# A change to a kernel

A Trainium2 kernel in Tile. Each change is traced through the code before it is run; then its result is given, and at the end why.

## The inputs

From the reference program:

~~~python
D_MODEL = 1024
BATCH = 1
SEQ = 1024
DEPTH = 2
DEC_BATCH = 1
DEC_SEQ = 64
PAST_LEN = 256
CHUNK = 64
N_META = 16
MIX_W = D_MODEL
CONV_W = MIX_W // 4
CONV_K = 3
MLA_HEADS = 8
QK_NOPE = 64
QK_ROPE = 32
V_DIM = 64
MLA_W = MLA_HEADS * V_DIM
Q_LORA = 256
KV_LORA = 128
RWKV_HEAD = 64
RWKV_W = MIX_W - CONV_W - MLA_W
RWKV_HEADS = RWKV_W // RWKV_HEAD
DECAY_LORA = 64
ICLR_LORA = 64
SHIFT_W = 3 * RWKV_W + DECAY_LORA + ICLR_LORA
IN_SPLITS = (CONV_W, CONV_W, CONV_W, CONV_W, Q_LORA, KV_LORA, QK_ROPE, MLA_W, SHIFT_W, RWKV_W)
IN_TOTAL = sum(IN_SPLITS)
IN_OFFSETS = tuple(np.cumsum(IN_SPLITS)[:-1].tolist())
RWKV_OFFSETS = (RWKV_W, 2 * RWKV_W, 3 * RWKV_W, 3 * RWKV_W + DECAY_LORA)
ROPE_BASE = 10000.0
RMS_EPS = 1e-6
GN_EPS = 64e-5
QBLOCK = 128
NEG = -1e30
FAR_CHUNK = 2 ** 30
kernel_name = 'hybrid_conv_mla_rwkv7_stream_step'
~~~

The reference program's inputs, by name, type and shape:

~~~text
x_prompt: float32 [1, 1024, 1024]
x_sample: float32 [1, 64, 1024]
cache_ckv: float32 [2, 1, 256, 128]
cache_krope: float32 [2, 1, 256, 32]
state_conv: float32 [2, 1, 2, 256]
state_shift: float32 [2, 1, 896]
state_wkv: float32 [2, 1, 4, 64, 64]
meta_tokens: float32 [16, 1024]
norm_g: float32 [2, 1024]
w_in: float32 [2, 1024, 3104]
conv_w: float32 [2, 3, 256]
q_norm_g: float32 [2, 256]
w_uq: float32 [2, 256, 768]
kv_norm_g: float32 [2, 128]
w_ukv: float32 [2, 128, 1024]
shift_mu: float32 [2, 896]
decay_w0: float32 [2, 256]
decay_w2: float32 [2, 64, 256]
iclr_a0: float32 [2, 256]
iclr_a2: float32 [2, 64, 256]
key_kk: float32 [2, 256]
key_ka: float32 [2, 256]
bonus_rk: float32 [2, 256]
lnx_w: float32 [2, 256]
lnx_b: float32 [2, 256]
w_out: float32 [2, 1024, 1024]
final_g: float32 [1024]
~~~

## The kernel

This version passes the check below. Parts that the changes do not touch are left out, as marked.

~~~python
from contextlib import ExitStack
import numpy as np
import concourse.bacc as bacc
import concourse.bass as bass
import concourse.tile as tile
from concourse import mybir
from concourse.bass_utils import run_bass_kernel_spmd
F32 = mybir.dt.float32
F32R = mybir.dt.float32r
I32 = mybir.dt.int32
BF16 = mybir.dt.bfloat16
AF = mybir.ActivationFunctionType
ALU = mybir.AluOpType
AX = mybir.AxisListType
DEPTH = 2
# ... lines 16 to 19 left out
DEC = 64
# ... lines 21 to 27 left out
GN = 384
GROUPS = ((0, 336), (336, 384), (720, 384))
# ... lines 30 to 32 left out
BLK = 16
SLOTS = {"x1": (T, 8), "x2": (T, 8), "w": (T, 5), "raw": (1024, 1), "z": (TP, 14), "tp": (TP, 4)}
# ... lines 35 to 61 left out
C_ID, C_BO, C_TRI, C_TRI0, C_X1, C_X2, C_BLK, NCST = 0, 128, 256, 384, 512, 640, 768, 832
# ... lines 63 to 72 left out
class Meter:
# ... lines 74 to 76 left out
        self.seen, self.rings, self.small = {}, {}, False
# ... lines 78 to 105 left out
    def note(self, eng, op, args, kw):
# ... lines 107 to 113 left out
        if eng == "tensor":
# ... lines 115 to 121 left out
            small = l.dtype == F32 and min(size(l), l.shape[0]) == 64
# ... lines 123 to 148 left out
    def last(self, name):
# ... lines 150 to 161 left out
class Net:
    def __init__(self, ctx, tc, nc, I, O, depth):
        self.tc, self.nc, self.I, self.O, self.depth = tc, Meter(nc), I, O, depth
        self.n = 0
        pool = lambda **k: ctx.enter_context(tc.tile_pool(**k))
        self.cp = pool(name="cp", bufs=1)
# ... lines 168 to 172 left out
    def S(self, tag, s, dt=F32):
        w, bufs = SLOTS[tag]
        return self.nc.take(tag, self.sp.tile([128, w], dt, tag=tag, name=self.nm(s), bufs=bufs), bufs)
    def small(self, s, shape, dt=F32, bufs=1, tag=None):
        return self.nc.take(tag or s, self.sp.tile(shape, dt, tag=tag or s, name=self.nm(s), bufs=bufs), bufs)
# ... lines 178 to 247 left out
    def mm(self, out, lhs, rhs, start, stop, group=True):
        self.nc.tensor.matmul(out, lhs, rhs, start=start, stop=stop, skip_group_check=not group)
        self.pump()
    def tr(self, out, src, ident):
        self.nc.tensor.transpose(out, src, ident)
        self.pump()
    def consts(self):
        nc, I = self.nc, self.I
# ... lines 256 to 265 left out
    def c(self, a, n):
        return self.cst[:, a:a + n]
    def params(self, l):
        nc, I = self.nc, self.I
# ... lines 270 to 275 left out
    def lora_weights(self, l):
        nc, I = self.nc, self.I
# ... lines 278 to 285 left out
        nc.scalar.activation(out, ps, AF.Ln, scale=scale, bias=eps)
        nc.scalar.activation(out, out, AF.Exp, scale=-0.5)
    def sigmoid(self, out, src, scale=1.0, nbias=None):
        nc = self.nc
        kw = {} if nbias is None else {"bias": nbias}
        nc.scalar.activation(out, src, AF.Exp, scale=-scale, **kw)
        nc.scalar.activation(out, out, AF.Ln, bias=1.0)
        nc.scalar.activation(out, out, AF.Exp, scale=-1.0)
# ... lines 294 to 297 left out
    def rms_inv(self, tiles, width):
        nc = self.nc
        rs = self.S("tp", "rs")
        for a, n in GROUPS:
            ps = self.psp("ssq")
            q = [self.tmp("sq")[:, :n] for _ in tiles]
# ... lines 304 to 321 left out
        ps = self.psp("ssq")
# ... lines 323 to 331 left out
    def norm(self, out, src, g, b=0, eng=None):
# ... lines 333 to 367 left out
        ps = self.psp("prj")
# ... lines 369 to 380 left out
    def inproj(self, l, h, ms, begin=None, ready=None):
        nc, I, O = self.nc, self.I, self.O
# ... lines 383 to 386 left out
        w, xs = {}, {}
# ... lines 388 to 429 left out
    def inproj_rest(self, l, h):
        nc, I, O = self.nc, self.I, self.O
        gs = list(enumerate(GROUPS))
# ... lines 433 to 443 left out
        rs = self.rms_inv(cq, 256)
        for m in range(2):
            nc.vector.scalar_tensor_tensor(out=cq[m][:, :T], in0=cq[m][:, :T], scalar=self.p(P_QG + m),
                                           in1=rs[:, :T], op0=ALU.mult, op1=ALU.mult)
        self.cq = cq
        rs = self.rms_inv([ckv], 128)
        nc.vector.scalar_tensor_tensor(out=ckv[:, :T], in0=ckv[:, :T], scalar=self.p(P_KVG), in1=rs[:, :T],
                                       op0=ALU.mult, op1=ALU.mult)
# ... lines 452 to 454 left out
        shared, krt = self.S("tp", "kr", F32R), self.S("tp", "krt")
        kr = shared.bitcast(F32)
        for g, (a, n) in gs:
            ps = self.psp("prj")
            for k in range(KT):
                for i in (0, 1) if k == 0 else (1, 0):
                    o, m = ((ps, w[:, k].rearrange("p i c -> p (i c)")), (ps[:64], w[:, k, 0]))[i]
                    self.mm(o[:, :n], m, h[i][k][:, a:a + n], start=k == i == 0, stop=k == KT - 1 and i == 0)
            t, r = krt[:64, a:a + n], kr[:32, a:a + n]
            nc.scalar.activation(t, ps[64:128, :n], AF.Copy)
            nc.vector.tensor_tensor(out=t, in0=ps[:64, :n], in1=t, op=ALU.add)
            self.norm(t, t, g, eng=nc.gpsimd)
            for o, b, e in ((r, 0, 64), (t[0:32], 32, 96)):
                nc.vector.scalar_tensor_tensor(out=o, in0=t[b:b + 32], scalar=1.0 / SCALE,
                                               in1=self.rot[e:e + 32, a:a + n], op0=ALU.mult, op1=ALU.mult)
            nc.vector.tensor_tensor(out=r, in0=r, in1=t[0:32], op=ALU.add)
# ... lines 471 to 473 left out
        nc.sync.dma_start(krc, I["krc"][l])
# ... lines 475 to 478 left out
        for m in range(2):
            xin, u, cv = self.S("tp", "xin"), self.S("tp", "u"), self.S("tp", "cv")
            w = next(self.cols)
            for g, (a, n) in gs:
                nc.scalar.activation(xin[:, a:a + n], self.project(w, h, g)[:, :n], AF.Copy)
# ... lines 484 to 489 left out
            for g, (a, n) in gs:
                ps = self.project(w, h, g)
                for b, e, s in ((a, min(a + n, DEC), 2), (max(a, DEC), a + n, 4)):
                    if e > b:
                        nc.vector.tensor_tensor(out=u[:, b + s:e + s], in0=ps[:, b - a:e - a], in1=xin[:, b:e],
                                                op=ALU.mult)
                yield
            for i, s in enumerate((64, 66 + NMETA + SEQ)):
                nc.sync.dma_start(O["conv"][l, m, i], u[:, s:s + 2])
            for b, e, s in ((0, DEC, 0), (DEC, T, 2)):
                nc.scalar.activation(cv[:, b:e], u[:, b + s:e + s], AF.Copy, scale=self.p(P_CW + 3 * m))
                for j in (1, 2):
                    nc.vector.scalar_tensor_tensor(out=cv[:, b:e], in0=u[:, b + s + j:e + s + j],
                                                   scalar=self.p(P_CW + 3 * m + j), in1=cv[:, b:e],
                                                   op0=ALU.mult, op1=ALU.add)
            for g, (a, n) in gs:
                self.norm(cv[:, a:a + n], cv[:, a:a + n], g, eng=nc.gpsimd)
            w = next(self.cols)
            for g, (a, n) in gs:
                nc.vector.tensor_tensor(out=cv[:, a:a + n], in0=self.project(w, h, g)[:, :n], in1=cv[:, a:a + n],
                                        op=ALU.mult)
                yield
            w = next(self.cols)
            for g, (a, n) in gs:
                t = xin[:, a:a + n]
                self.silu(t, self.project(w, h, g)[:, :n], g)
                nc.vector.tensor_tensor(out=cv[:, a:a + n], in0=cv[:, a:a + n], in1=t, op=ALU.mult)
# ... lines 517 to 519 left out
    def key_tiles(self):
        self.kc = self.S("z", "kc", F32R)[:, :4 * PAST].rearrange("p (j i n) -> p j i n", j=2, i=2)
        self.ka = [[self.S("z", "ka", F32R) for _ in range(2)] for _ in range(2)]
    def value_tiles(self):
        vt = [self.S("x1", "v") for _ in range(2)]
# ... lines 525 to 527 left out
    def attn_shared(self, g):
        nc = self.nc
        for i in range(2):
            for j in range(2):
# ... lines 532 to 536 left out
                nc.scalar.activation(d[64:96], x, AF.Copy)
                nc.vector.tensor_copy(d[96:128], x)
    def attn_load(self, l, pr):
        nc, I = self.nc, self.I
        u = self.small("u", [128, 512], tag=("tri", "lora")[pr % 2])
        w = {"cc": u[:, 0:256], "uk": u[:, 256:384], "uv": u[:, 384:512]}
        nc.sync.dma_start(w["uk"], I["w_uk"][l, :, 128 * pr:128 * (pr + 1)])
        nc.sync.dma_start(w["cc"], I["ckvc"][l])
        nc.sync.dma_start(w["uv"], I["w_uv"][l, :, 128 * pr:128 * (pr + 1)])
        return w
    def attn_load_uq(self, l, pr):
        raw, t = self.S("raw", "uq")[:, 0:512], self.S("w", "uq", F32R)
        self.nc.sync.dma_start(raw, self.I["w_uq"][l, pr])
        self.halves(t[:, 0:512], t[:, 512:1024], raw)
        return t[:, 0:512], t[:, 512:1024]
    def attn_keys(self, w, g):
        a, n = (0, PAST) if g is None else GROUPS[g]
        ps = self.psa("upk", "sc")
        self.mm(ps[:, :n], w["uk"], w["cc"] if g is None else self.ckv[:, a:a + n], start=True, stop=True)
# ... lines 556 to 558 left out
    def attn_values(self, w, b, m):
        cc, ckv = w["cc"], self.ckv
        src = [cc[:, 0:128], cc[:, 128:256], ckv[:, 0:PAD0], ckv[:, DEC:PAD0]]
        src += [ckv[:, PAD0 + 128 * j:PAD0 + 128 * (j + 1)] for j in range(8)]
        ps = self.psa("val", "sc")
        n = src[b].shape[1]
        for i in range(m):
            self.mm(ps[:n, 128 * i:128 * (i + 1)], src[b + i], w["uv"], start=True, stop=True)
        self.evict(self.vs(b, m)[:n], ps[:n, :128 * m])
    def evict(self, out, ps):
        nc = self.nc
        if nc.free["scalar"] < nc.free["vector"] + LEAN:
            nc.scalar.activation(out, ps, AF.Copy)
        else:
            nc.vector.tensor_copy(out, ps)
    def cq_tiles(self):
        self.cqs = [self.S("x1", "cqhi", F32R) for _ in range(2)], [self.S("z", "cqlo", F32R) for _ in range(2)]
# ... lines 576 to 579 left out
    def queries(self, w, q0, n):
        nc, (wh, wl), (ch, cl) = self.nc, w["uq"], self.cqs
        if n > 256:
            hi, lo = (self.S("w", "qa", F32R)[:, :2 * n].rearrange("p (j n) -> p j n", j=2) for _ in range(2))
            v = [self.psa("upq", "sc")[:, :n].unsqueeze(1) for _ in range(2)]
        else:
            hi, lo = self.S("w", "qa", F32R)[:, :1024].rearrange("p (i j n) -> i p j n", i=2, j=2)
            ps = self.psa("upq", "sc").rearrange("p (j n) -> p j n", j=2)
            v = [ps[:, j:j + 1] for j in range(2)]
        for j in range(2):
            for k in range(2):
                c, t = slice(128 * (2 * k + j), 128 * (2 * k + j + 1)), slice(q0, q0 + n)
                for i, (a, b) in enumerate(((wh, ch), (wh, cl), (wl, ch))):
                    self.mm(v[j][:, 0, :], a[:, c], b[k][:, t], start=k == i == 0, stop=k == 1 and i == 2)
        for d, h, x in [(ps, hi, lo)] if n <= 256 else [(v[j], hi[:, j:j + 1], lo[:, j:j + 1]) for j in range(2)]:
            j = d.shape[1]
            t = self.tmp("qt")[:, :j * n].rearrange("p (j n) -> p j n", j=j)
            nc.vector.tensor_tensor(out=t, in0=d, in1=self.rot[:, q0:q0 + n].unsqueeze(1).to_broadcast([128, j, n]), op=ALU.mult)
            nc.scalar.activation(h, t, AF.Copy)
            nc.gpsimd.tensor_tensor(out=x, in0=t, in1=h.bitcast(F32), op=ALU.subtract)
        return hi, lo
    def score(self, ps, q, k, start, stop):
        for i, (a, b) in enumerate(((q[0], k[0]), (q[0], k[1]), (q[1], k[0]))):
            self.mm(ps, a, b, start=start and i == 0, stop=stop and i == 2)
    def attention(self, l):
# ... lines 605 to 608 left out
        at = {x: n for n, x in enumerate(steps)}
        qa, keyed, valued, pt, turned, gates = {}, set(), set(), {}, [], {}
        count = {"scored": 0, "begun": 0, "p": 0, "out": 0, "jobs": 0}
        reached = lambda what, x: (lambda: count[what] >= x)
        def prepare():
# ... lines 614 to 616 left out
            for pr in range(4):
# ... lines 618 to 627 left out
                for g in (None, 0, 1, 2):
                    if pr == 0:
                        self.attn_shared(g)
                    yield reached("scored", at[pr, -1, 0]), w["uk"], w["cc"], "sc"
                    self.attn_keys(w, g)
                    keyed.add((pr, g))
# ... lines 634 to 641 left out
                for x in ((0, 2), (2, 1), (3, 1), (4, 4), (8, 4)):
                    yield reached("out", 5 * pr), w["uv"], "sc"
                    self.attn_values(w, *x)
                    valued.add((pr, x[0]))
                self.valued = pr == 3
                for u in (1, 2, 3):
                    yield (reached("begun", at[pr, u - 1, 0]),)
# ... lines 649 to 651 left out
                if pr < 3:
                    yield (reached("begun", at[pr, 3, 0]),)
                    w = self.attn_load(l, pr + 1)
                    w["uq"] = self.attn_load_uq(l, pr + 1)
        def scores():
            for pr, u, j in steps:
# ... lines 658 to 662 left out
                st = self.small("st", [128, 16], bufs=4)
                out = []
                for i in blocks:
# ... lines 666 to 676 left out
                    for c, (b, e) in enumerate(zip(cuts, cuts[1:])):
                        tag = "sc" if e - b > NMETA else "tr"
# ... lines 679 to 683 left out
                        if u < 0:
                            self.mm(ps[:m, :n], self.hide[:, :m], self.hide[:, 192:192 + n], start=True, stop=False)
                            self.score(ps[:m, 0:PAST], q, [self.kc[:, j, x, :] for x in range(2)], False, False)
                            self.score(ps[:m, PAST:n], q, [x[:, 0:PAD0] for x in ka], False, True)
                        else:
                            last = c == npc - 1
                            self.score(ps[:, :e - b], q, [x[:, DEC + b:DEC + e] for x in ka], True, not last)
                            if last:
                                self.mm(ps[:, e - b - 64:e - b], self.hide[:, 0:128], self.hide[:, 128:192], start=False, stop=True)
                        nc.vector.tensor_reduce(out=nm[:, c:c + 1], in_=ps[:m, :e - b], op=ALU.max, axis=AX.X, negate=True)
# ... lines 694 to 696 left out
                    else:
                        nc.vector.tensor_reduce(out=mi, in_=nm, op=ALU.min, axis=AX.X)
                    p = self.S("x2", "p")[:m]
                    for c, (b, e, ps) in enumerate(pcs):
                        nc.scalar.activation(p[:, b:e], ps[:m, :e - b], AF.Exp, bias=mi, accum_out=sm[:, c:c + 1])
                    if npc > 1:
                        nc.vector.tensor_reduce(out=den, in_=sm[:, :npc], op=ALU.add, axis=AX.X)
                    nc.vector.reciprocal(den, den)
                    if nc.free["gpsimd"] + 1.2e-3 * n + POOL < nc.free["vector"]:
                        nc.gpsimd.tensor_tensor(out=p[:, :n], in0=p[:, :n], in1=den.to_broadcast([m, n]), op=ALU.mult)
                    else:
                        nc.vector.tensor_scalar(p[:, :n], p[:, :n], den, None, op0=ALU.mult)
# ... lines 709 to 719 left out
        def transpose():
            for pr, u in units:
                yield (reached("scored", at[pr, u, 1] + 1),)
                ps2 = [pt[pr, u, j] for j in range(2)]
                q0, n = span(u)
                gates[pr, u] = self.small("gt", [128, 256], bufs=2)
                nc.sync.dma_start(gates[pr, u][:, :n], self.gd[2 + pr, :, q0:q0 + n])
                for js in jobs(u):
                    key = lambda b: (0, 128, PAST)[b] if u < 0 else 0 if b == 3 else NMETA + 128 * (b - 4)
                    yield lambda: len(turned) - count["jobs"] < JOBS, *ps2[0], *ps2[1], "tr"
                    ps = self.psa("tr", "tr")
                    for b, k, c, m, o, _, _ in js:
                        for j, p in enumerate(ps2):
                            for i, x in enumerate(p):
                                if o <= 128 * i:
                                    w, d = x.shape[0], c + j * m + 128 * i - o
                                    self.tr(ps[:k, d:d + w], x[:, key(b):key(b) + k], self.c(C_ID, w)[:w])
                    k, e = js[0][1], max(x[2] + 2 * x[3] for x in js)
                    t = self.small("pt", [128, 512], bufs=JOBS)[:k, :e]
                    self.evict(t, ps[:k, :e])
                    turned.append(t)
                count["p"] -= len(ps2[0]) + len(ps2[1])
        def outputs():
            for pr, u in units:
                todo, po = jobs(u), None
                while todo:
                    size = -(-len(todo) // -(-len(todo) // BATCH))
                    batch, todo = todo[:size], todo[size:]
                    blocks = [b for js in batch for b, *_ in js]
                    yield (lambda: len(turned) >= count["jobs"] + size and all((pr, 4 * (b // 4) if b > 3 else 0 if b < 2 else b) in valued for b in blocks),)
                    ts = turned[count["jobs"]:count["jobs"] + size]
                    yield *ts, *(self.v[b][:k] for js in batch for b, k, *_ in js), *(() if po else ("po",))
                    po = po or self.ps("po", "po")
                    for t, js in zip(ts, batch):
                        for b, k, c, m, o, start, stop in js:
                            for j in range(2):
                                r = slice(64 * j, 64 * j + 64)
                                self.mm(po[r, o:o + m], self.v[b][:k, r], t[:, c + j * m:c + (j + 1) * m], start=start, stop=stop)
                    count["jobs"] += size
                q0, n = span(u)
                yo = self.small("yo", [128, 256], bufs=2)
                nc.vector.tensor_tensor(out=yo[:, :n], in0=po[:, :n], in1=gates[pr, u][:, :n], op=ALU.mult)
                nc.sync.dma_start(self.yd[4 + pr, :, q0:q0 + n], yo[:, :n])
                count["out"] += 1
# ... lines 764 to 770 stand in the diff
                if i:
                    yield (lambda: i - 1 in begun,)
                yield (lambda: {6, p[1], 2 + p[1], 4 + p[1]} <= self.have,)
                yield from self.rwkv_prep(l, i, *p)
                made[i] = self.made
            self.prepped = True
        def scan():
            for i, p in enumerate(parts):
                yield (lambda: i in made,)
                begun.add(i)
                yield from self.rwkv_scan(l, i, *p, *made[i])
                done[i] = self.scanned
        def finish():
            for i, p in enumerate(parts):
# ... lines 785 to 790 stand in the diff
        nc, I, O = self.nc, self.I, self.O
        tag = self.rwkv_tag(i)
        S = lambda s: self.S(tag, s)
        gc = slice(GN * g, GN * (g + 1))
        lora = self.small("lora", [128, 512])[:, :GN]
        nc.sync.dma_start(lora, self.zd[6, :, gc])
        wl = lora[0:64]
        self.sigmoid(wl, wl, 2.0)
        nc.vector.tensor_scalar(wl, wl, 2.0, -1.0, op0=ALU.mult, op1=ALU.add)
        wr = S("wr")
        r, k, v = (wr[:, GN * x:GN * (x + 1)] for x in range(3))
        for x, m in ((k, 2), (r, 0), (v, 4)):
            nc.sync.dma_start(x, self.zd[m + hp, :, gc])
# ... lines 804 to 821 stand in the diff
                    start=True, stop=True)
        nc.vector.tensor_tensor(out=bb.rearrange("p (t f) -> p t f", f=128),
                                in0=ps[:, :GN].rearrange("p (t f) -> p t f", f=128),
                                in1=self.w0b[:, hc].unsqueeze(1).to_broadcast([128, 3, 128]), op=ALU.add)
        self.sigmoid(bb, bb)
        ps = rp("icl")
# ... lines 828 to 835 stand in the diff
        nc.vector.tensor_scalar(rn, ps[:, :GN], 1e-24, None, op0=ALU.max)
        nc.scalar.activation(rn, rn, AF.Ln)
        nc.scalar.activation(rn, rn, AF.Exp, scale=-0.5)
        nc.vector.scalar_tensor_tensor(out=kk, in0=k, scalar=self.p(P_KK + hp), in1=rn, op0=ALU.mult, op1=ALU.mult)
        yield bb, "rw"
        ps = rp("cum")
        for t in range(3):
            tri = self.c(C_TRI0 if g == 0 and t == 0 else C_TRI, 128)
            self.mm(ps[:, 128 * t:128 * (t + 1)], bb[:, 128 * t:128 * (t + 1)], tri, start=True, stop=True)
        nc.scalar.activation(e1, ps[:, :GN], AF.Exp)
# ... lines 846 to 890 stand in the diff
        scr = nc.dram_tensor(f"tri{l}_{g}_{hp}", (3, 6, 8, BLK, BLK), F32).ap()
        nc.sync.dma_start(scr[0].rearrange("t b r k -> (b r) t k"), dg)
# ... lines 893 to 909 stand in the diff
            nc.vector.tensor_tensor(out=tm[:, :n, n + 1:], in0=up[:, :n, n:n + 1].to_broadcast(o), in1=up[:, n:n + 1, n + 1:].to_broadcast(o),
                            op=ALU.mult)
            nc.vector.tensor_tensor(out=up[:, :n, n + 1:], in0=up[:, :n, n + 1:], in1=tm[:, :n, n + 1:], op=ALU.add)
        nc.gpsimd.memset(tri[:, 0].rearrange("p r k -> p (r k)")[:, 0:BLK * BLK:BLK + 1], 1.0)
# ... lines 914 to 920 stand in the diff
        for y, d in ((1, dq), (2, dt)):
# ... lines 922 to 928 stand in the diff
            o = ps[:, :GN].rearrange("p (t n) -> p t n", n=64)
            for t in range(6):
                for c in range(2):
                    self.mm(o[cr(c), t, :], lhs[cr(c), t, :], rhs[cr(c), t, :], start=True, stop=True)
            return o
        mk = lambda i: self.lev[:, i].unsqueeze(1).to_broadcast([128, 6, 64])
        o = prod(A, Tm)
        nc.scalar.activation(Pm, o, AF.Copy)
        yield Pm, "rw"
        oq, ot = prod(Pm, Q), prod(Q, Pm)
        nc.vector.copy_predicated(Q, mk(0), oq)
        nc.vector.copy_predicated(Tm, mk(1), ot)
        yield Q, Tm, "rw"
        lo, hi = slice(0, 32), slice(32, 64)
        rows = lambda c, x: slice(64 * c + x.start, 64 * c + x.stop)
        def block(dst, r, cc, lhs, lc, rhs, k):
            ps = rp("inv")
            o = ps[:, :GN].rearrange("p (t n) -> p t n", n=64)
            for t in range(6):
                for c in range(2):
                    self.mm(o[rows(c, r), t, cc], lhs[rows(c, k), t, lc], rhs[rows(c, k), t, cc], start=True, stop=True)
            nc.scalar.activation(dst[rows(0, r), :, cc], o[rows(0, r), :, cc], AF.Copy)
            nc.vector.tensor_copy(dst[rows(1, r), :, cc], o[rows(1, r), :, cc])
# ... lines 952 to 1012 stand in the diff
                    nc.vector.tensor_scalar(dst[b, b], ps[b, b], dc[b, ci:ci + 1], None, op0=ALU.mult)
                else:
                    nc.vector.scalar_tensor_tensor(out=dst[b, b], in0=ps[b, b], scalar=dc[b, ci:ci + 1], in1=sd[b, b],
                                                   op0=ALU.mult, op1=ALU.add)
# ... lines 1017 to 1048 stand in the diff
        nc.vector.tensor_tensor(out=v6(y), in0=v6(y), in1=b6(1), op=ALU.mult)
        yield y, "rs"
        ps = self.ps("ym", "rs")
        for t in range(3):
            self.tr(ps[:, 128 * t:128 * (t + 1)], y[:, 128 * t:128 * (t + 1)], self.c(C_ID, 128))
        y = fm
        yield (ps,)
        nc.scalar.activation(y, ps[:, :GN], AF.Identity, scale=self.p(P_LW + hp), bias=self.p(P_LB + hp))
        nc.gpsimd.tensor_tensor(out=y, in0=y, in1=bon, op=ALU.add)
        gate = sq
        a, n = GROUPS[g]
        for b, e, s in (((0, PAD0, 0), (PAD0, n, PAD1 - PAD0)) if g == 0 else ((0, n, 0),)):
            nc.sync.dma_start(gate[:, b + s:e + s], self.gd[hp, :, a + b:a + e])
            nc.gpsimd.tensor_tensor(out=y[:, b + s:e + s], in0=y[:, b + s:e + s], in1=gate[:, b + s:e + s], op=ALU.mult)
            nc.sync.dma_start(self.yd[2 + hp, :, a + b:a + e], y[:, b + s:e + s])
    def mix(self, main, side, streams, fill):
        self.solo = self.prepped = self.projected = self.valued = self.queried = self.halved = False
        self.scored = self.steps = self.spent = 0
        streams = [[(), q] for q in streams]
        early = streams[ORDER.index("prepare")]
# ... lines 1069 to 1075 left out
    def half_weight(self, l, m, i):
        raw, t = self.S("raw", "wraw")[:, 0:512], self.S("w", "wo", F32R)
        hi, lo = t[:, 0:512], t[:, 512:1024]
        self.nc.sync.dma_start(raw, self.I["w_out"][l, m, :, 512 * i:512 * (i + 1)])
        self.halves(hi, lo, raw)
        return hi, lo
    def outproj_first(self, l, xres):
# ... lines 1083 to 1086 left out
        for k, (s, t) in enumerate((("tp", "tp"), ("tp", "tp"), ("x1", "x1"), ("x1", "x1"))):
            hi.append(self.S(s, "yhi", F32R))
            lo.append(self.S(t, "ylo", F32R))
            raw = self.S("z", "yraw")[:, :T]
# ... lines 1091 to 1094 left out
        def load(m):
            if m:
                ws[m] = self.half_weight(l, m, 0)
            self.xn.append(self.S("z", "xn"))
            nc.sync.dma_start(self.xn[m][:, :T], xres[m])
        slot = lambda m: m < 4 or m < 6 and self.halved or m == 6 and self.valued or self.queried
        for m in range(KT):
# ... lines 1102 to 1107 left out
            for a, n in GROUPS:
                yield wl, hi[0][:, a:a + n], lo[0][:, a:a + n], "fill", lambda: m < HOLD or self.scored >= HELD
                ps = self.psa("prj", "fill") if self.racing else self.psp("prj")
                for k in range(4):
                    c = slice(128 * k, 128 * (k + 1))
                    for i, (w, x) in enumerate(((wh, hi), (wh, lo), (wl, hi))):
                        if k or i:
                            yield hi[k][:, a:a + n], lo[k][:, a:a + n]
                        self.mm(ps[:, :n], w[:, c], x[k][:, a:a + n], start=k == i == 0, stop=k == 3 and i == 2)
                x = self.xn[m][:, a:a + n]
                nc.vector.tensor_tensor(out=x, in0=ps[:, :n], in1=x, op=ALU.add)
    def outproj(self, l, h):
        nc, xn = self.nc, self.xn
        hi, lo = [self.S("z", "yhi", F32R) for _ in range(4)], [self.S("tp" if k else "z", "ylo", F32R) for k in range(4)]
# ... lines 1122 to 1127 left out
        acc = self.S("z", "acc")
        ws = {}
        def part(m, g, a, n):
            ps = self.psp("prj")
            wh, wl = ws[m]
            for k in range(4):
                c = slice(128 * k, 128 * (k + 1))
                for i, (w, x) in enumerate(((wh, hi), (wh, lo), (wl, hi))):
                    self.mm(ps[:, :n], w[:, c], x[k][:, a:a + n], start=k == i == 0, stop=k == 3 and i == 2)
            x = xn[m][:, a:a + n]
            nc.vector.tensor_tensor(out=x, in0=ps[:, :n], in1=x, op=ALU.add)
# ... lines 1139 to 1141 left out
            if not h and m in SHARED:
                nc.scalar.activation(x, x, AF.Copy, scale=self.p(P_FG + m))
# ... lines 1144 to 1161 left out
    def output(self, x, acc, a, n):
        nc, per = self.nc, min(4, T // n)
        r = acc[:, a:a + n]
        for b in range(0, KT, per):
            ks = range(b, min(b + per, KT))
            out = self.S(("x1", "x2")[b // per % 2], "out")[:, :len(ks) * n].rearrange("p (k n) -> p k n", n=n)
            for k in ks:
                c, o = x[k][:, a:a + n], out[:, k - b, :]
                if k in SHARED:
                    nc.gpsimd.tensor_tensor(out=o, in0=c, in1=r, op=ALU.mult)
                else:
                    nc.vector.scalar_tensor_tensor(out=o, in0=c, scalar=self.p(P_FG + k), in1=r, op0=ALU.mult, op1=ALU.mult)
            nc.sync.dma_start(self.O["y"][b:b + len(ks), :, a:a + n].rearrange("k p n -> p k n"), out)
    def run(self):
        nc, I, O, tc = self.nc, self.I, self.O, self.tc
        nc.scalar.preload_act_table_set("natural_log_exp_and_others")
        x = [self.S("z", "x") for _ in range(KT)]
        acc = self.S("z", "acc")
        self.ones = self.cp.tile([128, 128], F32, name="ones")
        nc.vector.memset(self.ones, 1.0)
        self.eps = self.cp.tile([128, 2], F32, name="eps")
        nc.vector.memset(self.eps[:, 0:1], RMS_EPS)
        nc.vector.memset(self.eps[:, 1:2], GN_EPS)
        def load(g):
            a, n = GROUPS[g]
            for k in range(KT):
                nc.sync.dma_start(x[k][:, a:a + n], I["x"][k, :, a:a + n])
        self.params(0)
        self.cols = self.columns(0)
        next(self.cols)
        load(0)
# ... lines 1193 to 1198 stand in the diff
        h = parts()
        for l in range(self.depth):
            self.yd = nc.dram_tensor(f"yd{l}", (KT, 128, T), F32).ap()
            self.gd = nc.dram_tensor(f"gd{l}", (6, 128, T), F32).ap()
            self.zd = nc.dram_tensor(f"zd{l}", (7, 128, TP), F32).ap()
            self.rs = self.S("w", "rs")
            def begin(g):
                if l == 0:
                    for k in range(KT):
                        self.scaled(h, x[k], k, g)
                    for k in range(KT):
                        self.sumsq(acc, x[k], k, GROUPS[g])
            self.have = set()
            self.inproj(l, h, MIXED[:EARLY], begin, lambda g: self.inv(self.rs, acc, GROUPS[g]))
            self.mix(self.inproj_rest(l, h), self.rwkv(l), self.attention(l), self.outproj_first(l, xres))
            last = l == self.depth - 1
            if not last:
                self.params(l + 1)
                self.lora_weights(l + 1)
                h = parts()
            x, acc = self.outproj(l, None if last else h)
            if not last:
# ... lines 1221 to 1225 left out
def build(tc, nc, I, O, depth=DEPTH):
    with ExitStack() as ctx:
        Net(ctx, tc, nc, I, O, depth).run()
def constants():
# ... lines 1230 to 1247 left out
    cst[:, C_ID:C_ID + 128] = np.eye(128)
    same = (i[:, None] // 64) == (i[None, :] // 64)
# ... lines 1250 to 1254 left out
    up, upi = f[:, None] < n[None, :], f[:, None] <= n[None, :]
    blk = (f[:, None] // BLK) == (n[None, :] // BLK)
    cst[:, C_X1:C_X1 + 64] = up & blk
    cst[:, C_X1 + 64:C_X1 + 128] = upi
    cst[:, C_X2:C_X2 + 64] = up
    cst[:, C_X2 + 64:C_X2 + 128] = upi
    cst[:, C_BLK:C_BLK + 64] = blk
    lev = np.zeros((128, 2, 64), np.int32)
    rb, cb = f[:, None] // BLK, n[None, :] // BLK
# ... lines 1264 to 1266 left out
def pack(a):
    g = {k: np.asarray(v) for k, v in a.items()}
    L = DEPTH
    x = np.concatenate([g["x_sample"][0], g["meta_tokens"], g["x_prompt"][0]], 0)
    cw, ql, kvl, rw = 256, 256, 128, 256
# ... lines 1272 to 1277 left out
    def tiles(w, starts, n=128):
# ... lines 1279 to 1283 left out
    swap = np.concatenate([np.arange(16, 32), np.arange(0, 16)])
    wkr = w_in[:, :, kr:kr + 32]
    wkr = np.concatenate([wkr, wkr[:, :, swap]], 2)
    uq = g["w_uq"].reshape(L, 256, HEADS, NOPE + ROPE)
    rope = uq[..., NOPE:]
    uq = np.concatenate([uq, rope[..., swap]], 3).reshape(L, 2, 128, 4, 2, 128)
# ... lines 1290 to 1292 left out
    fm = lambda v: v.reshape(L, -1, 128).transpose(0, 2, 1)
# ... lines 1294 to 1296 left out
    par = np.concatenate([fm(g["norm_g"]), fm(g["q_norm_g"]), fm(g["kv_norm_g"]), fm(g["shift_mu"]),
                          fm(g["state_shift"][:, 0]), fm(g["iclr_a0"]), fm(g["key_kk"]), fm(g["key_ka"]),
                          fm(g["bonus_rk"]), fm(g["lnx_w"]), fm(g["lnx_b"]), cwt, cst, fg], 2)
    zero = np.zeros_like(g["decay_w2"])
    out = {
# ... lines 1302 to 1307 left out
        "wkv": g["state_wkv"][:, 0].transpose(0, 1, 3, 2).reshape(L, 2, 128, 64),
# ... lines 1309 to 1311 left out
OUTS = {"y": (KT, 128, T), "ckv": (DEPTH, 128, T), "kr": (DEPTH, ROPE, T), "conv": (DEPTH, 2, 2, 128, 2),
        "shift": (DEPTH, 128, 7, 2), "wkv": (DEPTH, 2, 2, 128, 64)}
def unpack(r):
# ... lines 1315 to 1319 left out
    wkv = r["wkv"].reshape(DEPTH, 2, 4, 64, 64).transpose(0, 1, 2, 4, 3)
    return tuple(cc(o) for o in (
        y[PAD0:][None], y[:DEC][None],
        ckv[:, :, DEC:], kr[:, :, DEC:], conv[:, 1][:, None], shift[:, 0][:, None], wkv[:, 0][:, None],
        ckv[:, :, :DEC], kr[:, :, :DEC], conv[:, 0][:, None], shift[:, 1][:, None], wkv[:, 1][:, None]))
def kernel(**inputs):
    arrays = pack(inputs)
    nc = bacc.Bacc("TRN2", target_bir_lowering=False, num_devices=1, dynamic_dma_scratch_size=1024)
    I = {k: nc.dram_tensor(k, v.shape, mybir.dt.from_np(v.dtype), kind="ExternalInput").ap() for k, v in arrays.items()}
    O = {k: nc.dram_tensor("o_" + k, s, F32, kind="ExternalOutput").ap() for k, s in OUTS.items()}
    with tile.TileContext(nc) as tc:
        build(tc, nc, I, O)
    r = run_bass_kernel_spmd(nc, [arrays], core_ids=[0])
    return unpack({k: np.asarray(r.results[0]["o_" + k]) for k in OUTS})
~~~

## The check

Each version is built for the chip and then run in the instruction-level simulator with its race detector on. The run must end, and the outputs must be finite and agree with the reference within bounds. A version can fail by a data race, a semaphore race, a deadlock, NaN or inf, wrong values, a read of memory that it has not written, or a refusal by the build. The simulator fills memory that was never written with NaN and refuses most reads of bytes that still belong to an earlier tile. Tile gives a tile its slot at its first write; tiles of one tag take their slots in the order in which the code first writes them, while other ready work may be reordered; a deadlock over slots is found when the kernel is built.

## Change 1, to the kernel above

~~~diff
--- before.py
+++ after.py
@@ -764,7 +764,6 @@
         return [locals()[x]() for x in ORDER]
     def rwkv(self, l):
         parts = [(g, hp) for hp in range(2) for g in range(3)]
-        self.state = [None, None]
         made, begun, done = {}, set(), {}
         def prep():
             for i, p in enumerate(parts):
@@ -785,6 +784,9 @@
                 yield (lambda: i in done and ("gate", p[1]) in self.have,)
                 yield from self.rwkv_finish(l, *p, *done[i])
         return [finish(), scan(), prep()]
+    def state_tile(self):
+        self.turns_of_state += 1
+        return self.states[self.turns_of_state % len(self.states)]
     def rwkv_tag(self, i):
         return "z"
     def rwkv_prep(self, l, i, g, hp):
@@ -804,18 +806,22 @@
         yield lora, k, "rw"
         rp = lambda s: self.ps(s, "rw")
         hc = slice(128 * hp, 128 * hp + 128)
-        wa, wb = S("wa"), S("wb")
-        e1, e2, a = (wa[:, GN * x:GN * (x + 1)] for x in range(3))
-        ar = wb[:, 0:2 * GN].rearrange("p (i t) -> p i t", i=2)
-        kk, rn, bb = wb[:, 0:GN], wb[:, GN:2 * GN], wb[:, 2 * GN:3 * GN]
+        wa, wq, wx = S("wa"), S("wq"), S("wx")
+        third = lambda w, x: w[:, GN * x:GN * (x + 1)]
+        e1, e2, a = (third(wa, x) for x in range(3))
+        kk, rn, bb = third(wq, 0), third(wq, 1), third(wx, 2)
         ch = lambda x: x.rearrange("p (c t) -> p c t", t=64)
-        wt = S("wt")
-        tm = [wt[:, GN * i:GN * (i + 1)] for i in range(3)]
-        def turned(d, src):
+        pair = lambda x: x.rearrange("p (t c n) -> p t c n", c=2, n=64)
+        cs = lambda t, c: slice(128 * t + 64 * c, 128 * t + 64 * c + 64)
+        cr = lambda c: slice(64 * c, 64 * c + 64)
+        def turned(src):
             ps = rp("tm")
             for t in range(3):
-                self.tr(ps[:, 128 * t:128 * (t + 1)], src[:, 128 * t:128 * (t + 1)], self.c(C_ID, 128))
-            nc.scalar.activation(d, ps[:, :GN], AF.Copy)
+                self.tr(ps[:, 128 * t:128 * (t + 1)], src(t), self.c(C_ID, 128))
+            return ps[:, :GN].rearrange("p (t f) -> p t f", f=128)
+        def spread(dst, ps, swap):
+            for x in range(2):
+                self.evict(dst[cr(x)].rearrange("p (t c f) -> p t c f", t=3, c=2)[:, :, 1 - x if swap else x, :], ps[cr(x)])
         ps = rp("ldp")
         for t in range(3):
             self.mm(ps[:, 128 * t:128 * (t + 1)], lora[:, 128 * t:128 * (t + 1)], self.w2[:, hc],
@@ -828,8 +834,6 @@
         self.mm(ps[:, :GN], self.w2[:, 256 + 128 * hp:384 + 128 * hp], lora, start=True, stop=True)
         nc.scalar.activation(kk, k, AF.Square, scale=self.p(P_KK + hp))
         self.sigmoid(a, ps[:, :GN], nbias=self.na0[:, hp:hp + 1])
-        yield bb, "rw"
-        turned(tm[0], v)
         yield kk, "rw"
         ps = rp("kkn")
         self.mm(ps[:, :GN], self.c(C_BO, 128), kk, start=True, stop=True)
@@ -846,45 +850,49 @@
         nc.scalar.activation(e2, ps[:, :GN], AF.Exp, scale=-1.0)
         dc = self.small("dc", [128, 6], bufs=2)
         nc.gpsimd.tensor_copy(dc, ch(e1)[:, :, 63])
+        wb, wt = S("wb"), S("wt")
+        ar = wb.rearrange("p (t s n) -> p t s n", t=3, n=64)
+        kb, at = wt[:, 0:768], third(wt, 2).rearrange("p (t f) -> p t f", t=3)
+        kb6 = kb.rearrange("p (c f) -> p c f", f=128)
         yield a, kk, e2
-        nc.vector.tensor_tensor(out=bb, in0=kk, in1=a, op=ALU.mult)
-        nc.vector.tensor_tensor(out=bb, in0=bb, in1=e2, op=ALU.mult)
-        nc.vector.scalar_tensor_tensor(out=ch(kk)[:, :, 1:64], in0=ch(kk)[:, :, 1:64], scalar=-1.0, in1=ch(e1)[:, :, 0:63],
-                                       op0=ALU.mult, op1=ALU.mult)
-        nc.vector.tensor_scalar(ch(kk)[:, :, 0:1], ch(kk)[:, :, 0:1], -1.0, None, op0=ALU.mult)
-        nc.gpsimd.tensor_tensor(out=rn, in0=r, in1=e1, op=ALU.mult)
+        nc.vector.tensor_tensor(out=rn, in0=kk, in1=a, op=ALU.mult)
+        for c in range(2):
+            nc.vector.tensor_tensor(out=pair(bb)[:, :, 1 - c, :], in0=pair(rn)[:, :, c, :], in1=pair(e2)[:, :, c, :], op=ALU.mult)
+            nc.vector.scalar_tensor_tensor(out=ar[:, :, 1 - c, 1:64], in0=pair(kk)[:, :, c, 1:64], scalar=-1.0, in1=pair(e1)[:, :, c, 0:63],
+                                           op0=ALU.mult, op1=ALU.mult)
+            nc.vector.tensor_scalar(ar[:, :, 1 - c, 0:1], pair(kk)[:, :, c, 0:1], -1.0, None, op0=ALU.mult)
+        nc.gpsimd.tensor_tensor(out=ar[:, :, 2:6:3, :], in0=pair(r), in1=pair(e1), op=ALU.mult)
         nc.vector.tensor_scalar(a, a, self.p(P_KA + hp), self.oka[:, hp:hp + 1], op0=ALU.mult, op1=ALU.add)
         nc.gpsimd.tensor_tensor(out=k, in0=k, in1=a, op=ALU.mult)
         nc.vector.scalar_tensor_tensor(out=r, in0=r, scalar=self.p(P_RK + hp), in1=k, op0=ALU.mult, op1=ALU.mult)
         kt = a
         nc.vector.tensor_tensor(out=kt, in0=k, in1=e2, op=ALU.mult)
         yield bb, "rw"
-        turned(tm[1], bb)
+        spread(kb, turned(lambda t: bb[:, 128 * t:128 * (t + 1)]), True)
         yield kt, "rw"
-        turned(tm[2], kt)
-        vT, bT, kT = (d.rearrange("p (t f) -> p t f", t=3) for d in tm)
-        yield tm[2], rn, "rw"
-        wq, wx, wi = S("wq"), S("wx"), wa
+        spread(kb, turned(lambda t: kt[:, 128 * t:128 * (t + 1)]), False)
+        yield ar[:, :, 2:6:3, :], "rw"
+        wi = wa
         v4 = lambda x, n: x.rearrange("p (j t n) -> p j t n", j=2, n=n)
         X1, X2 = v4(wq[:, 0:768], 128), v4(wx[:, 0:768], 128)
         AV = v4(wq[:, 768:1152], 64)
-        A, Tm, Pm = (v4(wi[:, GN * i:GN * (i + 1)], 64) for i in range(3))
+        A, Tm, Pm = (v4(third(wi, i), 64) for i in range(3))
         quad = [(t, c) for t in range(3) for c in range(2)]
-        cs = lambda t, c: slice(128 * t + 64 * c, 128 * t + 64 * c + 64)
-        cr = lambda c: slice(64 * c, 64 * c + 64)
         msk = lambda x, n: self.c(x, n).unsqueeze(1).to_broadcast([128, 3, n])
-        def chunks(X, lhs, m):
+        arc = lambda t, c, j: ar[cr(j), t, 0:6:5, :] if c else ar[cr(j), t, 1:3, :]
+        def chunks(X, lhs, m, swap):
             pj = [rp("x0"), rp("x1")]
             for t, c in quad:
+                x = 1 - c if swap else c
                 for j in range(2):
-                    self.mm(pj[j][cr(c), 128 * t:128 * (t + 1)].rearrange("p (i n) -> p i n", i=2), lhs[cr(j), cs(t, c)],
-                                     ar[cr(j), :, cs(t, c)], start=True, stop=True)
+                    self.mm(pj[j][cr(x), 128 * t:128 * (t + 1)].rearrange("p (i n) -> p i n", i=2), lhs[cr(j), cs(t, x)],
+                            arc(t, c, j), start=True, stop=True)
             for j in range(2):
                 p3 = pj[j][:, :GN].rearrange("p (t n) -> p t n", t=3)
                 nc.vector.tensor_tensor(out=X[:, j], in0=p3, in1=msk(m, 128), op=ALU.mult)
                 if X is X1:
                     nc.scalar.activation(A[:, j], p3[:, :, 0:64], AF.Copy)
-        chunks(X1, bb, C_X1)
+        chunks(X1, bb, C_X1, True)
         dg = self.small("dg", [128, 6, BLK])
         nc.vector.tensor_reduce(out=dg, in_=wq[:, 0:768].rearrange("p (t n) -> p t n", n=128)[:, :, 0:64].rearrange("p t (b k) -> p t k b", k=BLK),
                                 op=ALU.add, axis=AX.X)
@@ -893,17 +901,27 @@
         tri = self.small("tri", [128, 512])[:48].rearrange("p (i r k) -> p i r k", i=2, k=BLK)
         nc.sync.dma_start(tri[:, 0], scr[0].rearrange("t b r k -> (t b) r k"))
         yield X1, "rw"
-        chunks(X2, kt, C_X2)
+        chunks(X2, kt, C_X2, False)
         yield r, "rw"
         ps = rp("bon")
         self.mm(ps[:, :GN], self.c(C_BO, 128), r, start=True, stop=True)
         nc.vector.tensor_tensor(out=bb, in0=ps[:, :GN], in1=v, op=ALU.mult)
+        uv = wr[:, 0:768]
+        uv6 = uv.rearrange("p (c f) -> p c f", f=128)
+        yield v, "rw"
+        spread(uv, turned(lambda t: v[:, 128 * t:128 * (t + 1)]), False)
+        yield ar, "rw"
+        nc.scalar.activation(at, turned(lambda t: wb[:, GN * t:GN * t + 128]), AF.Copy)
+        yield X2, uv, "rw"
         jtc = [(j, t, c) for j in range(2) for t in range(3) for c in range(2)]
-        ps = rp("av")
-        o = ps[:, :GN].rearrange("p (j t n) -> p j t n", j=2, n=64)
+        ps = [rp("av"), rp("yv")]
+        o = [x[:, :GN].rearrange("p (j t n) -> p j t n", j=2, n=64) for x in ps]
         for j, t, c in jtc:
-            self.mm(o[cr(c), j, t, :], X2[cr(c), j, t, 0:64], vT[cr(c), t, cr(j)], start=True, stop=True)
-        nc.scalar.activation(AV, o, AF.Copy)
+            for i in range(2):
+                self.mm(o[i][cr(c if i else 1 - c), j, t, :], X2[cr(c), j, t, 64 * i:64 * i + 64], uv6[cr(c), 2 * t + c, cr(j)],
+                        start=True, stop=True)
+        nc.scalar.activation(AV, o[0], AF.Copy)
+        nc.scalar.activation(X2[:, :, :, 64:128], o[1], AF.Copy)
         up, tm = tri[:, 0], tri[:, 1]
         for n in range(1, BLK - 1):
             o = [48, n, BLK - 1 - n]
@@ -914,7 +932,7 @@
         nc.vector.tensor_copy(tm, up.rearrange("p r k -> p k r"))
         nc.sync.dma_start(scr[1:3].rearrange("x t b r k -> (t b) x r k"), tri)
         dq, dt = dg, self.small("dt", [128, 6, BLK])
-        spread = lambda x: x.unsqueeze(2).to_broadcast([128, 6, 4, BLK])
+        wide = lambda x: x.unsqueeze(2).to_broadcast([128, 6, 4, BLK])
         blk = self.c(C_BLK, 64).rearrange("p (b k) -> p b k", k=BLK).unsqueeze(1).to_broadcast([128, 6, 4, BLK])
         Q = wq[:, 0:768].rearrange("p (t n) -> p t n", n=128)[:, :, 0:64]
         A, Tm, Pm = (x.rearrange("p j t n -> p (j t) n") for x in (A, Tm, Pm))
@@ -922,7 +940,7 @@
             nc.sync.dma_start(d, scr[y].rearrange("t b r k -> (b r) t k"))
         yield dq, dt
         for y, d, o in ((1, dq, Q), (2, dt, Tm)):
-            nc.vector.tensor_tensor(out=o.rearrange("p t (b k) -> p t b k", k=BLK), in0=spread(d), in1=blk, op=ALU.mult)
+            nc.vector.tensor_tensor(out=o.rearrange("p t (b k) -> p t b k", k=BLK), in0=wide(d), in1=blk, op=ALU.mult)
         yield Q, Tm, "rw"
         def prod(lhs, rhs):
             ps = rp("inv")
@@ -952,61 +970,55 @@
         block(Pm, hi, lo, A, hi, Tm, lo)
         yield Pm, "rw"
         block(Q, lo, hi, Pm, lo, Q, hi)
-        yield (Q,)
-        self.made = dc, wb, wt, wq, wx
-    def rwkv_scan(self, l, i, g, hp, dc, wb, wt, wq, wx):
+        yield Q, AV, at, "rw"
+        ps = [rp("w"), rp("w")]
+        o = lambda c, j, x: ps[c][cr(j), 192 * x:192 * (x + 1)].rearrange("p (t n) -> p t n", n=64)
+        for j in range(2):
+            for t, c in quad:
+                b = cr(1 - c)
+                self.mm(o(c, j, 0)[:, t, :], at[b, t, cr(j)], X1[b, j, t, 0:64], start=True, stop=True)
+                self.mm(o(c, j, 1)[:, t, :], X1[b, j, t, 0:64], AV[b, j, t, :], start=True, stop=True)
+        for c in range(2):
+            self.evict(ar[:, :, 3 + c, :], ps[c][:, 0:192].rearrange("p (t n) -> p t n", n=64))
+            for j in range(2):
+                self.evict(AV[cr(1 - c), j], o(c, j, 1))
+        yield ar, AV
+        self.made = dc, wb, kb6, uv6, wq, wx
+    def rwkv_scan(self, l, i, g, hp, dc, wb, kb, uv, wq, wx):
         nc, I, O = self.nc, self.I, self.O
-        state = self.state
         rp = lambda s: self.ps(s, "rs")
-        ar = wb[:, 0:2 * GN].rearrange("p (i t) -> p i t", i=2)
-        vT, bT, kT = (wt[:, GN * i:GN * (i + 1)].rearrange("p (t f) -> p t f", t=3) for i in range(3))
         v4 = lambda x, n: x.rearrange("p (j t n) -> p j t n", j=2, n=n)
-        X1, X2 = v4(wq[:, 0:768], 128), v4(wx[:, 0:768], 128)
-        Q = X1[:, :, :, 0:64]
-        AV, UU = v4(wq[:, 768:1152], 64), wx[:, 768:1152].rearrange("p (t f) -> p t f", t=3)
+        X1, X2, QAV = v4(wq[:, 0:768], 128), v4(wx[:, 0:768], 128), v4(wq[:, 768:1152], 64)
         quad = [(t, c) for t in range(3) for c in range(2)]
-        cs = lambda t, c: slice(128 * t + 64 * c, 128 * t + 64 * c + 64)
         cr = lambda c: slice(64 * c, 64 * c + 64)
-        ss = self.S(self.rwkv_tag(i), "ss")[:, 0:768].rearrange("p (c n) -> p c n", n=128)
-        nc.gpsimd.memset(ss, 0.0)
+        two = lambda x: x.rearrange("p (j n) -> p j n", j=2)
+        if g == 0:
+            nc.gpsimd.memset(X2[cr(1), :, 0, 0:64], 0.0)
         for t, c in quad:
             ci = 2 * t + c
             sample, meta = g == 0 and ci == 0, g == 0 and ci == 1
+            b = cr(1 - c)
             if sample:
+                s = self.state_tile()
                 for j in range(2):
-                    nc.sync.dma_start(ss[cr(j), 0, cr(j)], I["wkv"][l, hp, cr(j), :])
-            elif ci == 0:
-                nc.vector.tensor_copy(ss[:, 0, :], state[hp])
-            if not meta:
+                    nc.sync.dma_start(s[cr(j), cr(j)], I["wkv"][l, hp, cr(j), :])
+            elif not meta:
+                s = self.state
+            if meta:
+                nc.vector.tensor_copy(two(uv[b, ci, :]), QAV[b, :, t, :])
+            else:
+                yield s, "rs"
                 sd = self.small("sd", [128, 128])
-                nc.scalar.activation(sd, ss[:, ci, :], AF.Copy, scale=dc[:, ci:ci + 1])
-            xs = self.small("xs", [128, 128])
-            avc = AV[cr(c), :, t, :]
-            x3 = xs[cr(c), :].rearrange("p (j n) -> p j n", j=2)
-            if meta:
-                nc.vector.tensor_copy(x3, avc)
-            else:
+                nc.scalar.activation(sd, s, AF.Copy, scale=dc[:, ci:ci + 1])
                 ps = rp("xp")
-                self.mm(ps[:, 0:128], ar[:, 0, 128 * t:128 * (t + 1)], ss[:, ci, :], start=True, stop=True)
-                nc.vector.tensor_tensor(out=x3, in0=ps[cr(c), 0:128].rearrange("p (j n) -> p j n", j=2), in1=avc, op=ALU.add)
-            yield x3, "rs"
-            ps = rp("up")
-            for j in range(2):
-                self.mm(ps[cr(c), cr(j)], Q[cr(c), j, t, :], xs[cr(c), cr(j)], start=True, stop=True)
-            nc.vector.tensor_copy(UU[cr(c), t, :], ps[cr(c), 0:128])
-            yield UU[cr(c), t, :], "rs"
+                self.mm(ps[:, 0:128], wb[:, GN * t + 128 + 128 * c:GN * t + 256 + 128 * c], s, start=True, stop=True)
+                nc.vector.tensor_tensor(out=two(uv[b, ci, :]), in0=two(ps[b, 0:128]), in1=QAV[b, :, t, :], op=ALU.add)
+                nc.scalar.activation(X2[cr(c), :, t, 0:64], two(ps[cr(c), 0:128]), AF.Copy)
+            yield uv[b, ci, :], "rs"
             ps = rp("sp")
-            for x, y, z in ((kT, vT, True), (bT, UU, False)):
-                for j in range(2):
-                    self.mm(ps[cr(j), cr(j)], x[cr(c), t, cr(j)], y[cr(c), t, cr(j)], start=z, stop=not z)
+            self.mm(ps[:, 0:128], kb[:, ci, :], uv[:, ci, :], start=True, stop=True)
             last = g == 2 and ci == 5
-            if sample or last:
-                dst = self.small("so", [128, 128], bufs=3)
-            elif ci == 5:
-                dst = self.small("so", [128, 128], bufs=3)
-                nc.gpsimd.memset(dst, 0.0)
-            else:
-                dst = ss[:, ci + 1, :]
+            dst = self.state_tile()
             for j in range(2):
                 b = cr(j)
                 if meta:
@@ -1017,32 +1029,29 @@
             if sample or last:
                 for j in range(2):
                     nc.sync.dma_start(O["wkv"][l, 1 if sample else 0, hp, cr(j), :], dst[cr(j), cr(j)])
-            elif ci == 5:
-                state[hp] = dst
-            yield dst, "rs"
+            self.state = dst
+        nc.gpsimd.tensor_tensor(out=X2[:, :, :, 0:64], in0=X2[:, :, :, 0:64], in1=X2[:, :, :, 64:128], op=ALU.add)
+        yield uv, "rs"
         ps = rp("yp")
-        o = lambda t, c: ps[cr(c), 128 * t:128 * (t + 1)]
-        seen = set()
-        for t, c in quad:
-            if g or 2 * t + c != 1:
-                self.mm(o(t, c), ar[:, 1, cs(t, c)], ss[:, 2 * t + c, :], start=c not in seen, stop=False, group=False)
-                seen.add(c)
         for t in range(3):
             for j in range(2):
-                for i, (X, V) in enumerate(((X2, vT), (X1, UU))):
-                    for c in range(2):
-                        self.mm(o(t, c)[:, cr(j)], X[cr(c), j, t, 64:128], V[cr(c), t, cr(j)], start=False,
-                                stop=t == 2 and j == i == 1, group=False)
-        self.scanned = ps, wb, wx
-    def rwkv_finish(self, l, g, hp, ps, wb, wy):
-        nc, bon = self.nc, wb[:, 2 * GN:3 * GN]
-        y, sq, fm = wy[:, 0:GN], wy[:, GN:2 * GN], wy[:, 2 * GN:3 * GN]
+                for c in range(2):
+                    b = cr(1 - c)
+                    self.mm(ps[cr(c), 128 * t + 64 * j:128 * t + 64 * j + 64], X1[b, j, t, 64:128], uv[b, 2 * t + c, cr(j)],
+                            start=True, stop=True)
+        self.scanned = ps, wq, wx
+    def rwkv_finish(self, l, g, hp, ps, wq, wx):
+        nc, bon = self.nc, wx[:, 2 * GN:3 * GN]
+        y, sq, fm = wq[:, 0:GN], wq[:, GN:2 * GN], wq[:, 2 * GN:3 * GN]
         gs = self.small("gs", [128, 2, 6], bufs=2)
         v6 = lambda x: x.rearrange("p (c n) -> p c n", n=64)
         b6 = lambda i: gs[:, i, :].unsqueeze(2).to_broadcast([128, 6, 64])
-        nc.vector.tensor_reduce(out=gs[:, 0, :], in_=v6(ps[:, :GN]), op=ALU.add, axis=AX.X)
+        tj = lambda x: x.rearrange("p (t j n) -> p t j n", j=2, n=64)
+        y0 = wx[:, 0:768].rearrange("p (j t n) -> p t j n", j=2, n=128)[:, :, :, 0:64]
+        nc.vector.tensor_tensor(out=tj(y), in0=tj(ps[:, :GN]), in1=y0, op=ALU.add)
+        nc.vector.tensor_reduce(out=gs[:, 0, :], in_=v6(y), op=ALU.add, axis=AX.X)
         nc.vector.tensor_scalar(gs[:, 0, :], gs[:, 0, :], 1.0 / 64, None, op0=ALU.mult)
-        nc.vector.tensor_tensor(out=v6(y), in0=v6(ps[:, :GN]), in1=b6(0), op=ALU.subtract)
+        nc.vector.tensor_tensor(out=v6(y), in0=v6(y), in1=b6(0), op=ALU.subtract)
         nc.scalar.activation(sq, y, AF.Square)
         nc.vector.tensor_reduce(out=gs[:, 1, :], in_=v6(sq), op=ALU.add, axis=AX.X)
         self.rsqrt(gs[:, 1, :], gs[:, 1, :], 1.0 / 64, self.eps[:, 1:2])
@@ -1193,6 +1202,9 @@
         load(1)
         load(2)
         self.consts()
+        self.states, self.turns_of_state = [self.cp.tile([128, 128], F32, name=f"state{i}") for i in range(4)], 0
+        for z in self.states:
+            nc.gpsimd.memset(z, 0.0)
         self.lora_weights(0)
         xres = I["x"]
         parts = lambda: ([self.S("x1", "hhi", F32R) for _ in range(KT)], [self.S("x2", "hlo", F32R) for _ in range(KT)])
~~~

### Trace

1. The diff in order.
   - `rwkv`: the list `self.state` goes.
   - `state_tile` is added: a rotation over `self.states`.
   - `rwkv_prep`: `wq`, `wx` are now taken early and `wb`, `wt` late (tag "z"). `turned` returns PSUM, and `spread` evicts it into half-partition blocks.
   - Operands: `ar` becomes [128,3,6,64] in `wb`. `bb` has its chunks swapped. `kb` and `at` lie in `wt`, `uv` in `wr`.
   - `chunks` gains `swap`. The `av` step also makes `yv` into X2. `spread` for masks is renamed `wide`.
   - New W products go to two "rw" PSUM tiles and are evicted to `ar` slots 3 and 4 and to AV.
   - `rwkv_scan`: `ss`, `xs`, `so` go. There is one state matmul and one update matmul per chunk.
   - `rwkv_finish`: takes `wq`, `wx`, and adds `y0` to the PSUM result.
   - `run`: four state tiles in `cp`, memset to zero.

2. State tiles. Could the block-diagonal state carry stale off-diagonal data? All four are zeroed by `nc.gpsimd.memset(z, 0.0)` in `run`. Later writes are only `s[cr(j), cr(j)]` and `dst[b, b]`, so off-diagonal blocks stay zero. First trips (g=0): the sample takes tile 1 by DMA and its result tile 2; meta writes tile 3; the next chunk reads tile 3 and writes tile 0. The reader always holds the tile from the turn before, and Tile orders the reuse. The meta chunk reads no `s` and does not use `sd`. For hp=1 the g=0 part reloads the sample, so nothing leaks from hp=0. How a tag is derived from `name=f"state{i}"` is not printed; four distinct names point to four slots.

3. "z" slots. Held by the scan before: wb, wt, wq, wx, ss = 5. Now: wb, wt, wr, wq, wx = 5. Prep takes 6 in both versions, and finish keeps 2 in both. The peak over those three streams is 13 either way, so this change adds no slot demand. The timing of other holders is left out.

4. Layout of `ar`. For chunk c, a goes to slot 1-c and r to `2:6:3`, that is slot 2 for c=0 and 5 for c=1. `arc` picks slots 1,2 for c=0 and 0,5 for c=1: a then r both times. The scan slice `GN*t+128+128*c` gives slots 2,3 (r0, W0) for c=0 and 4,5 (W1, r1) for c=1. Thus rows `b = cr(1-c)` of the product hold W·S and rows `cr(c)` hold r·S, as the two consumers assume. Slots 3 and 4 are written by `self.evict(ar[:, :, 3 + c, :], ...)` before `made` is set.

5. `kb` and `uv`. Transposed `bb` has rows 0-63 for chunk 1; `spread(..., True)` places them at c=1, and rows 64-127 at c=0. `kt` is placed unswapped. So chunk 0 holds k in rows 0-63 and b below, and chunk 1 the reverse. `uv` holds v in `cr(c)` and receives U in `cr(1-c)` before `kb[:, ci, :]` multiplies it. Each row of each block is written before the read. `uv` overwrites r and k columns 0-767; the last read of r is the `bon` matmul just before, and v at 768-1151 is untouched.

6. PSUM. Do different row tiles meet in one bank and quadrant? The Trainium skill's PSUM page says two TensorE writes from different row tiles of one tiling mode into one bank × quadrant collide.
   - `chunks`: row tile j writes only `pj[j]`.
   - `av`: `o[0]` quadrants 1-c are fed only by row tile c; `o[1]` is another tile.
   - W step: `ps[c]` is fed only from row tile 1-c.
   - `yp`: rows cr(c) are fed only from row tile 1-c.

   All matmuls there use `start=True, stop=True`, so no open group shares bits. Two live "rw" tiles already occur in `pj` and in `oq, ot`. This closes.

7. W evictions. `AV[cr(1-c), j]` takes `o(c, j, 1)` from partitions cr(j), a shift between halves when j differs from 1-c. It is a single-input copy; `nc.scalar.activation(t, ps[64:128, :n], ...)` into `krt[:64]` makes the same kind of shift, and the SBUF page's rule concerns dim 0 stepping one row, which holds. Both shapes are [64,3,64].

8. W algebra. `at` has chunk 1 in rows 0-63 and chunk 0 in rows 64-127, matching `b = cr(1-c)`. Contracting over s gives aᵀQ with features on cr(j), and Qᵀ·AV with tokens on rows. The inverse, dg round trip and `block` work on each 64-row half alike, so the half swap in X1 does not disturb them.

9. Scan tail. `X2[cr(c), :, t, 0:64]` is filled for every non-meta chunk, and the meta half is zeroed by the memset of `X2[cr(1), :, 0, 0:64]`. Then gpsimd adds `X2[..., 64:128]`, all SBUF operands, which is legal for that engine. Result layout: axes (j, t, n).

10. `rwkv_finish`. Does the sum pair the same (t, j)? `yp` writes columns `128*t + 64*j`, so PSUM and y are ordered t, j, n, as the later 128-column transposes need. `tj` is `x.rearrange("p (t j n) -> p t j n", j=2, n=64)`: shape [128, 3, 2, 64]. `y0` is `wx[:, 0:768].rearrange("p (j t n) -> p j t n", j=2, n=128)[:, :, :, 0:64]`: shape [128, 2, 3, 64]. `nc.vector.tensor_tensor(out=tj(y), in0=tj(ps[:, :GN]), in1=y0, op=ALU.add)` is therefore given 3×2×64 against 2×3×64. Flat pairing by hand: the second 64-run is t=0, j=1 in PSUM, but j=0, t=1 in `y0`. Third: t=1, j=0 against j=0, t=2. Fourth: t=1, j=1 against j=1, t=0. Only the first and sixth runs agree. No line reorders either side.

11. How that shows. The element counts match (384), so an encoder looking only at counts would emit it and add the wrong heads and chunks, giving finite wrong y. The printed code, however, aligns shapes even where flat order would serve: `out=v6(y), in0=v6(ps[:, :GN])`, `two(ps[b, 0:128])`, and the matmul output `.rearrange("p (i n) -> p i n", i=2)` over contiguous columns. That habit may point to a builder that compares operand shapes, which would then stop at this instruction while tracing; this is a guess. The Trainium skill does not say.

12. Weighing. State rotation, row tiles, slots and first writes all close. The operand mismatch in `rwkv_finish` is certain on every schedule, since every part runs it. The forecast is a refusal at build over unequal operand shapes; if the builder takes it, wrong values follow. A pass would require the mismatched pairing to be harmless, and step 10 excludes that.

Verdict before the run: the build refuses it (chance of passing: 4 in 100).

### Result

The version passed the check. It also gave the right result on a Trainium2 chip.

## Why change 1 passed

A near version failed with a data race:

~~~text
PsumBankConflict: PSUM bank conflict (core 0): PE WRITE(w_164_1343) and the earlier PE WRITE(w_164_1343) both use PSUM bank 5, partitions 0-31, and nothing orders them: the earlier instruction is PE instruction #724 and engine PE is only synchronized with PE instructions through #710. PSUM collision: two Tensor Engine matmuls from different row tiles (stationary operands at SBUF partitions 64 and 0, tiling mode 64x64) write the same PSUM bank quadrant (partitions 0-63 and 0-63) without ordering. The PE array runs different row tiles of one tiling mode concurrently; on trn2 this is NRT error 1004 (PSUM_COLLISION) at 4 or more fp32 columns per matmul and silently wrong sums at 1-2 columns.
[cut]
~~~

From that version to this one:

~~~diff
--- before.py
+++ after.py
@@ -972,15 +972,15 @@
         block(Q, lo, hi, Pm, lo, Q, hi)
         yield Q, AV, at, "rw"
-        ps = [rp("w"), rp("qav")]
-        o = ps[1][:, :GN].rearrange("p (j t n) -> p j t n", j=2, n=64)
-        for t, c in quad:
+        ps = [rp("w"), rp("w")]
+        o = lambda c, j, x: ps[c][cr(j), 192 * x:192 * (x + 1)].rearrange("p (t n) -> p t n", n=64)
+        for j in range(2):
+            for t, c in quad:
+                b = cr(1 - c)
+                self.mm(o(c, j, 0)[:, t, :], at[b, t, cr(j)], X1[b, j, t, 0:64], start=True, stop=True)
+                self.mm(o(c, j, 1)[:, t, :], X1[b, j, t, 0:64], AV[b, j, t, :], start=True, stop=True)
+        for c in range(2):
+            self.evict(ar[:, :, 3 + c, :], ps[c][:, 0:192].rearrange("p (t n) -> p t n", n=64))
             for j in range(2):
-                b = cr(1 - c)
-                self.mm(ps[0][cr(j), cs(t, c)], at[b, t, cr(j)], X1[b, j, t, 0:64], start=True, stop=True)
-        for j, t, c in jtc:
-            b = cr(1 - c)
-            self.mm(o[b, j, t, :], X1[b, j, t, 0:64], AV[b, j, t, :], start=True, stop=True)
-        nc.scalar.activation(ar[:, :, 3:5, :], pair(ps[0][:, :GN]), AF.Copy)
-        nc.vector.tensor_copy(AV, o)
+                self.evict(AV[cr(1 - c), j], o(c, j, 1))
         yield ar, AV
         self.made = dc, wb, kb6, uv6, wq, wx
~~~

The W step could most easily have broken. Each `ps[c]` now receives products for two head halves and two kinds, x=0 (aᵀQ) and x=1 (Qᵀ·AV). Every stationary operand is `at[b, t, cr(j)]` or `X1[b, j, t, 0:64]` with `b = cr(1 - c)`. Bank tile `ps[0]` is therefore fed only from rows 64-127 and `ps[1]` only from rows 0-63. The line that keeps it right is `o = lambda c, j, x: ps[c][cr(j), 192 * x:192 * (x + 1)]...`, which selects the PSUM tile by c.

The near version wrote `ps[0][cr(j), cs(t, c)]` for both c. At one j, c=0 comes from row tile 64 and c=1 from row tile 0, and both land in `cr(j)` of one bank. The message reports this: stationary operands at partitions 64 and 0, partitions 0-63 twice, in a `w_` tile. Its other product, `o[b, j, t, :]`, kept one row tile per quadrant.

The rule stands in the message and in the PSUM page: different row tiles of one tiling mode may not write one bank × quadrant unordered. The four 64×192 blocks fill 384 of the bank's 512 fp32 columns on both halves. `self.evict(AV[cr(1 - c), j], o(c, j, 1))` then moves each x=1 block to the token rows; the x=0 blocks go to `ar` without a shift.

The trace in hindsight. Step 10 failed. It took `y0` as giving [128, 2, 3, 64] and compared that with `tj` at [128, 3, 2, 64]. The result excludes this pairing, since mismatched heads and chunks would spoil y in every part. The view `y0` delivers axes t, j, n from the j, t, n columns, which is `"p (j t n) -> p t j n"`; then out, in0 and `y0` are all [128, 3, 2, 64] and pair element by element. The order of the target axes of `y0` was not copied with care, and reading that string again against `tj` would have shown it.

Step 11 built a builder's refusal on the false shapes, and step 12 called it certain; both fall. No second fault was named, so none remains to be looked for in the passing version.

Step 6 had the deciding fact, that `ps[c]` is fed only from row tile 1-c, and closed it correctly. Steps 2, 4, 5 and 8 recount correctly.

To carry over. When 64-row matmuls are packed into shared PSUM tiles, list for each bank and quadrant the stationary operand's start partition and require a single value unless the writes are ordered. When a forecast rests on a rearranged view, check the target axis order character by character before comparing shapes.
